# A change to a kernel

A Trainium2 kernel in raw Bass. Each change is traced through the code before it is run; then its result is given, and at the end why.

## The inputs

From the reference program:

~~~python
D_MODEL = 1024
BATCH = 1
SEQ = 256
DEPTH = 2
HEAD_DIM = 64
N_HEADS_TOTAL = D_MODEL // HEAD_DIM
N_SB_HEADS = N_HEADS_TOTAL // 4
DIL_GROUPS = ((128, 1), (512, 4), (2048, 16))
N_DIL_GROUPS = len(DIL_GROUPS)
HEADS_PER_GROUP = (N_HEADS_TOTAL - N_SB_HEADS) // N_DIL_GROUPS
N_DIL_HEADS = HEADS_PER_GROUP * N_DIL_GROUPS
D_DIL = N_DIL_HEADS * HEAD_DIM
D_DIL_OUT = HEADS_PER_GROUP * HEAD_DIM
D_SB = N_SB_HEADS * HEAD_DIM
D_IN = 3 * D_DIL + 3 * D_SB + 2 * D_MODEL
D_FF = 128 * ((8 * D_MODEL // 3 + 127) // 128)
ROPE_THETA = 500000.0
ROPE_DIM = HEAD_DIM // 4
Q_BLOCK = 128
RMS_EPS = 1e-6
ROPE_THETA_2 = 10000.0
NORM_EPS = 1e-6
NEG = -1e30
BRANCH_W = D_MODEL // 2
N_BRANCH = 4
NSA_HEADS = BRANCH_W // HEAD_DIM
NSA_KV = 2
NSA_R = NSA_HEADS // NSA_KV
CMP_LEN = 32
CMP_STRIDE = 16
CMP_HIDDEN = 256
SEL_LEN = 64
SEL_TOPK = 16
NSA_WINDOW = 512
SEL_Q_CHUNK = 32
FORCE_BONUS = 1e3
SWA_HEADS = BRANCH_W // HEAD_DIM
SWA_KV = 2
SWA_R = SWA_HEADS // SWA_KV
def setup_inputs(seed=0):
    out = dict(first_inputs(seed))
    for name, value in second_inputs(seed + 1).items():
        if name != "x":
            out[name + "_2"] = value
    return out
def setup_inputs(seed=0):
    import zlib
    import numpy as np
    out = dict(_drawn_inputs(seed))
    spreads = {}
    factors = {'swa_sinks_2': 5.754, 'conv_b_2': 4.17, 'conv_ln_b_2': 8.0, 'ffn_conv_b_2': 4.95}
    for name, (base, spread) in spreads.items():
        noise = np.random.default_rng([zlib.crc32(name.encode()), seed]).standard_normal(out[name].shape)
        drawn = base * np.exp(spread * noise) if base else spread * noise
        out[name] = jnp.asarray(drawn.astype(out[name].dtype))
    for name, factor in factors.items():
        out[name] = (out[name] * factor).astype(out[name].dtype)
    return out
~~~

## The kernel

This version passes the check below. Parts that the changes do not touch are left out, as marked.

~~~python
import numpy as np
import concourse.bass as bass
from concourse import mybir
from contextlib import ExitStack
F32 = mybir.dt.float32
F32R = mybir.dt.float32r
ALU = mybir.AluOpType
ACT = mybir.ActivationFunctionType
AX = mybir.AxisListType
P = 128
SEQ = 256
TT = SEQ // P
D = 1024
KC = D // P
DH = 64
FF = 2816
DEPTH = 2
EPS = 1e-6
BIG = 1e30
QSCALE = DH ** -0.5
ARENA = 12656
UNIT = 2048
UC = UNIT // KC
RING = 3
PAIRS = FF // UC
HALF = D // 2
# ... lines 27 to 39 left out
SWA_JOBS = NSA_H // 2
# ... lines 41 to 54 left out
BRC = 4
PAR_TILES = (16, 104, 96, 124, 124, 88, 88, 88, 88)
PAR_START = tuple(sum(PAR_TILES[:i]) for i in range(len(PAR_TILES)))
PAR_COLS = sum(PAR_TILES)
C_FFN1, C_MIX, C_FFN2, C_FINAL, C_MIXPRE, C_MIXPOST, C_FFNPRE, C_FFNPOST = 0, 16, 32, 48, 56, 72, 88, 104
C_CONVB, C_LNG, C_LNB, C_POOLS, C_POS = 120, 128, 136, 144, 152
C_CONVW = PAR_START[3]
# ... lines 62 to 68 stand in the diff
JOB_AT = 13
JOBS = SWA_JOBS + NSA_H
# ... lines 71 to 77 left out
BRANCH_ORDER = (2, 3, 1, 0)
FILLS = M2_W1 + NBR * 8
# ... lines 80 to 85 stand in the diff
BLK_STEPS = 8
SC_STEPS, SC_DEN = 4, 7
# ... lines 88 to 90 left out
def col_before(table, e):
    return sum(table[x] for x in COL_NORMS[:e])
# ... lines 93 to 150 left out
    return (np.eye(P, dtype=np.float32), np.ascontiguousarray(c1, np.float32), np.ascontiguousarray(c2, np.float32))
def hybrid_network(nc, A, ident_in, c1_in, c2_in, out):
    with ExitStack() as ctx:
        def sb(name, cols, dt=F32):
            return ctx.enter_context(nc.sbuf_tensor(name, [P, cols], dt))[:, :]
        def sem(name):
            return ctx.enter_context(nc.semaphore(name))
        def sems(name, n):
            return [sem(f"{name}{i}") for i in range(n)]
# ... lines 160 to 162 left out
        raw = view(sb("raw", RING * UNIT), s=RING, n=UNIT)
        whi = view(sb("whi", RING * UNIT, F32R), s=RING, n=UNIT)
        wlo = view(sb("wlo", RING * UNIT, F32R), s=RING, n=UNIT)
# ... lines 166 to 168 left out
        hhi = view(sb("hhi", KC * SEQ, F32R), c=KC, t=SEQ)
        phase(1)
        hlo = view(sb("hlo", KC * SEQ, F32R), c=KC, t=SEQ)
# ... lines 172 to 176 left out
        brhi = view(sb("brhi", 2 * BRC * SEQ, F32R), b=2, c=BRC, t=SEQ)
        phase(5)
        brlo = view(sb("brlo", 2 * BRC * SEQ, F32R), b=2, c=BRC, t=SEQ)
# ... lines 180 to 187 left out
        col_std, col_rec, col_tmp = (sb(n, 4) for n in ("col_std", "col_rec", "col_tmp"))
# ... lines 189 to 191 left out
        ones = sb("ones", P)
        consts = sb("consts", max(C1_N, C2_N))
        zeros = sb("zeros", 512, mybir.dt.bfloat16)
        eps_col = sb("eps_col", 1)
        gates = view(sb("gates", 16 * SEQ), c=16, t=SEQ)
        arena = sb("arena", ARENA)
        ps = ctx.enter_context(nc.psum_tensor("ps", [P, 8, 512], F32))[:, :, :]
        rstd_b = rstd[:, 0:SEQ]
# ... lines 200 to 205 left out
        xtok = view(arena[:, 0:TT * D], t=TT, n=D)
# ... lines 207 to 271 left out
        diag, diag1 = (view(x, t=TT, n=P) for x in (ssum, std[:, 0:SEQ]))
# ... lines 273 to 310 left out
        def bank(b, a=0, n=512):
            return ps[:, b, a:a + n]
        def banks(b, n):
            return ps.rearrange("p b n -> p (b n)")[:, b * 512:b * 512 + n]
        def par_col(c):
            return par[:, bass.ds(c, 1)]
        raw_ready = sems("raw_ready", RING)
# ... lines 318 to 325 stand in the diff
        x_turned, par_turned, par_ready, out_turned, out_copied_0, out_copied_1 = (
# ... lines 327 to 332 stand in the diff
        acc_done = sem("acc_done")
        gate_taken, act_done, scaled_done, up_taken, hid_hi, hid_ready = (
            sem(n) for n in ("gate_taken", "act_done", "scaled_done", "up_taken", "hid_hi", "hid_ready"))
        (unit_taken, rot_done, cos_done, sin_done, rope_done, s_half, s_done, s_taken, min_done, p_done, rec_done, p_normed,
         t_done, pt_taken, pv_done, ob_hi, ob_ready, gate_on, sb_z, sb_abs, sb_exp, sb_ln, sb_step, sb_after, sb_w,
         sb_wm, sb_pv, wp_done, gated, y_done, y_hi, y_ready) = (sem("m1_" + n) for n in (
# ... lines 339 to 341 left out
        (small_in, post_step, pad_zero, conv_first, conv_gate, conv_up,
# ... lines 343 to 346 left out
         pool_hi, pool_lo, gates_on, br_done, gated2, y2_done, y2_hi, y2_ready) = (sem("m2_" + n) for n in (
# ... lines 348 to 367 left out
        OUTPUTS = {1: (1, 0), 3: (1, 2), SWA_JOBS + 3: (1, 0), SWA_JOBS + 7: (1, 2)}
# ... lines 369 to 398 left out
            return f if f < 2 else 5 if f == 2 else (f - 3) % 2
        def bank2_free(f):
# ... lines 401 to 406 stand in the diff
                sp.wait_ge(lo_ready[slot], uses)
                sp.dma_start(raw[:, slot, 0:n].rearrange("p (k c) -> p k c", k=src.shape[1]), src) \
                    .then_inc(raw_ready[slot], 16)
            def block_of(w, l, r0, k, c0, n):
                return w.rearrange("l d c -> (l d) c")[bass.ds(l * w.shape[1] + r0, k * P), bass.ds(c0, n)] \
                    .rearrange("(k p) c -> p k c", p=P)
            def cols(w, l, c0, n=UC):
# ... lines 414 to 416 left out
            def ffn(l, uses, s0, w_gate, up0, w_up, w_down):
# ... lines 418 to 420 left out
                for p in range(1, PAIRS):
                    load(2, UNIT, uses(l, s0) + p - 1, cols(w_gate, l, p * UC))
                    if (l, s0, p) == (0, 0, 1) and uses is uses1:
                        for dst, src in par_loads:
                            sp.dma_start(dst, src).then_inc(par_in, 16)
                        sp.dma_start(consts[:, 0:C1_N], c1_in).then_inc(c1_in_s, 16)
                    load(0, UNIT, uses(l, s0) + p, cols(w_up, l, up0 + p * UC))
                    load(1, UNIT, uses(l, s0) + p, rows(w_down, l, (p - 1) * UC, UC // P))
                load(2, UNIT, uses(l, s0) + PAIRS - 1, rows(w_down, l, (PAIRS - 1) * UC, UC // P))
            def out_proj(l, uses, s, w):
                r = 0
                for k in OUT_CHUNKS:
# ... lines 433 to 442 stand in the diff
                for i in range(M1_PROJ):
                    load((s0 + i) % RING, UNIT, uses1(l, s0 + i), cols(A["w_in"], l, i * UC))
                for i, w in ((M1_PROJ, "w_proj_dil"), (M1_PROJ + 1, "w_proj_sb")):
                    load((s0 + i) % RING, UNIT, uses1(l, s0 + i), rows(A[w], l, 0, UNIT // D))
                out_proj(l, uses1, s0 + M1_OUT, A["w_out"])
                ffn(l, uses1, s0 + M1_END, A["ffn2_w_gate"], 0, A["ffn2_w_up"], A["ffn2_w_down"])
# ... lines 449 to 478 left out
            for n in range(2):
                half = slice(n * D // 2, (n + 1) * D // 2)
                sp.wait_ge(out_copied_1, n + 1)
                sp.dma_start(out[0, P:SEQ, half], otok[:, 1, half]).then_inc(out_s, 16)
            sp.wait_ge(out_s, 16 * 2 * TT)
        @block.tensor
        def _(pe):
# ... lines 486 to 491 left out
            def warm(n):
                for _ in range(n):
                    pe.matmul(bank(0), zeros[:, 0:P], zeros[:, :], start=True, stop=True, skip_group_check=True)
# ... lines 495 to 502 stand in the diff
                        c = k * UC + half * P
                        last = mm3(bank(b, half * SEQ, SEQ), whi[:, slot, c:c + P], wlo[:, slot, c:c + P], hhi[:, k, :],
                                   hlo[:, k, :], k == 0 and half == 0, k == KC - 1)
                    if k == KC - 1:
                        last.then_inc(used[slot], 1)
                for k in range(KC):
                    pe.wait_ge(h_ready, h_base + k + 1)
# ... lines 510 to 543 left out
            def project_tokens(slot, c0, n, width, o):
                for t in range(TT):
                    for k in range(KC):
                        c = k * width + c0
                        tok = slice(t * P, (t + 1) * P)
                        pe.matmul(o[:, t, :], hhi[:, k, tok], whi[:, slot, c:c + n], start=(k == 0), stop=False)
                        pe.matmul(o[:, t, :], hlo[:, k, tok], whi[:, slot, c:c + n], start=False, stop=False)
                        last = pe.matmul(o[:, t, :], hhi[:, k, tok], wlo[:, slot, c:c + n], start=False,
                                         stop=(k == KC - 1))
                return last
# ... lines 554 to 560 stand in the diff
                last.then_inc(stats_done, 1)
            def ffn(uses, f, start, odd, m=None):
                fp = f * PAIRS
# ... lines 564 to 581 left out
                        last.then_inc(used[slot], 1)
                start()
                for p in range(1, PAIRS):
                    if p >= 2:
                        pe.wait_ge(gate_taken, fp + p - 1)
                    if f == 0 and p == PAR_PAIR + 2:
                        pe.wait_ge(par_ready, len(PAR_TILES))
                    column_block(2, uses(0) + p - 1, gate_bank(p, odd))
# ... lines 590 to 595 stand in the diff
                pe.wait_ge(hid_ready, fp + PAIRS)
                down(2, uses(0) + PAIRS - 1, 0, False, True)
# ... lines 598 to 605 left out
            def out_proj(uses, s, y_ready, y_before, m=None):
                kc = 0
                for n in OUT_CHUNKS:
# ... lines 609 to 623 left out
                    if not final or m is None:
                        last.then_inc(used[slot], 1)
# ... lines 626 to 635 stand in the diff
                widened(post_event(m), (diag,))
                warm(WARM_POST)
            def pre_start(m, units, hn):
# ... lines 639 to 653 left out
            for t, done in ((0, x_in_0), (1, x_in_1)):
                pe.wait_ge(done, 16)
                for c in range(KC):
                    last = pe.transpose(bank(4 + c // 2, (c % 2) * SEQ + t * P, P), xtok[:, t, c * P:(c + 1) * P], ident)
                    if t == 1:
                        last.then_inc(x_turned, 1)
                if t == 0:
                    n = PAR_TILES[0]
                    pe.wait_ge(gain_in, 16)
# ... lines 663 to 811 left out
            def mixer2(l):
                hn = 3 * DEPTH + 2 * l
# ... lines 814 to 859 left out
                def times_v(j):
                    done = sum(x < j for x in OUTPUTS)
# ... lines 862 to 870 left out
                    first, final = j < SWA_JOBS, j < SWA_JOBS or kind == 1
# ... lines 872 to 1030 left out
            for c in range(KC):
                pe.wait_ge(x_updated, KC * X_EVENTS + c + 1 - KC)
# ... lines 1033 to 1037 left out
        def _(act):
            for t, done in ((0, x_in_0), (1, x_in_1)):
                act.dma_start(xtok[:, t, :], A["x"][0, t * P:(t + 1) * P, :]).then_inc(done, 16)
            act.dma_start(parrow[0:PAR_TILES[0], 0, :], chunks("norm_ffn1")).then_inc(gain_in, 16)
            def split_hi(slot, uses, n=UNIT):
                act.wait_ge(raw_ready[slot], 16 * uses + 16)
                act.wait_ge(used[slot], uses)
# ... lines 1045 to 1051 stand in the diff
            def enter_norm(n, gain):
                for c in range(KC):
                    act.wait_ge(x_updated, KC * n + c + 1)
                    h_high(par_col(gain + c), c)
                    norm_squares(n, c)
            def column_roots(e, src, n=0):
                act.wait_ge(col_sum, col_before(COL_SUMS, e + 1))
                act.activation(col_std[:, n:n + TT], src, ACT.Sqrt, bias=eps_col).then_inc(col_root, 1)
            def keep_wide(e):
                act.wait_ge(col_wide, e + 1)
                act.activation(rstd_b, bank(3, 0, SEQ), ACT.Copy).then_inc(col_kept, 1)
            def column_norm(e, x_event, gain, split):
                for c in range(KC):
                    act.wait_ge(x_updated, KC * x_event + c + 1)
# ... lines 1066 to 1068 left out
                    act.activation(sq[:, c % 4, :], xT[:, c, :], ACT.Square).then_inc(col_sq, 1)
# ... lines 1070 to 1075 left out
            def final_norm(split):
                act.wait_ge(fold_ready, 1)
                column_norm(0, 3 * DEPTH, fold, split)
                column_roots(0, bank(2, 0, 2 * TT).rearrange("p (t n) -> p t n", n=2)[:, :, 0])
                act.wait_ge(col_step, 3)
# ... lines 1081 to 1087 stand in the diff
                if n == 0:
                    first_norm()
# ... lines 1090 to 1096 stand in the diff
                    act.activation(act_out, gate_sb, ACT.Silu).then_inc(act_done, 1)
                def hidden_hi(p, buf):
                    act.wait_ge(up_taken, fp + p + 1)
                    act.activation(hidhi[:, buf, :, :], hidf, ACT.Copy).then_inc(hid_hi, 1)
                activate(0)
                split_hi(0, uses(0) + 1)
                hidden_hi(0, 0)
                for it in range(0, (PAIRS - 1) // 2):
                    for j in range(2):
                        p = it * 2 + (j + 1)
                        split_hi(1, uses(0) + p)
                        activate(p)
                        split_hi(2, uses(0) + p)
                        split_hi(0, uses(0) + p + 1)
                        hidden_hi(p, (j + 1) % 2)
                        if f == 0 and p == PAR_PAIR:
                            turned_par()
# ... lines 1114 to 1144 stand in the diff
                    s = s0 + i + 2
                    n = D if i + 2 in (M1_OUT, M1_OUT + 1) else UNIT
                    split_hi(s % RING, uses1(l, s), n)
                def probabilities(n):
                    pair, t = job1_of(n)
                    act.wait_ge(min_done, l * M1_JOBS + n + 1)
                    for i in range(2):
                        x = s1_of(pair, t)[:, i, :]
                        act.activation(x, x, ACT.Exp, bias=mn1[:, pair, t, i:i + 1], scale=-1.0,
                                       accum_out=den1[:, pair, t, i:i + 1]).then_inc(p_done, 1)
                def normalize(n):
                    pair, t = job1_of(n)
                    act.wait_ge(rec_done, l * M1_JOBS + n + 1)
                    for i in range(2):
                        x = s1_of(pair, t)[:, i, :]
                        act.activation(x, x, ACT.Copy, scale=rec1[:, pair, t, i:i + 1]).then_inc(p_normed, 1)
                def turned(n):
                    act.wait_ge(t_done, l * M1_TURNS + n + 1)
                    if n:
                        act.wait_ge(pv_done, l * M1_TURNS + n)
# ... lines 1165 to 1185 stand in the diff
                    for g in SB_GATES.get(i, ()):
                        gate_unit(l, g)
                    if i == SB_AT + 1:
# ... lines 1189 to 1191 left out
                        act.activation(sb_a, sb_a, ACT.Exp, scale=-1.0).then_inc(sb_exp, 1)
                        act.wait_ge(sb_exp, l + 1)
                        act.activation(sb_a, sb_a, ACT.Ln, bias=1.0).then_inc(sb_ln, 1)
                next_split(M1_PROJ)
                gate_unit(l, M1_PROJ - 1)
                for c in range(KC):
# ... lines 1198 to 1200 left out
                    act.activation(hhi[:, c, :], mixed1[:, c, :], ACT.Copy, scale=0.5).then_inc(y_hi, 1)
                for i in range(M1_PROJ + 2, M1_END):
                    next_split(i)
            def gate_unit(l, i):
                act.wait_ge(unit_taken, l * M1_PROJ + i + 1)
                part = gates[:, 2 * (i - M1_GATE):2 * (i - M1_GATE) + 2, :]
                act.activation(part, part, ACT.Tanh, scale=0.5).then_inc(gate_on, 1)
# ... lines 1208 to 1222 left out
            def ffn_conv(uses, l):
# ... lines 1224 to 1226 left out
                def last_tap(p, w):
                    act.wait_ge((gate_taken, up_taken)[w], fp + p + 1)
                    act.wait_ge(scaled_done, fp + p)
                    for c in range(2):
                        ch = C_FCONV + l * (4 * FCH) + w * (FCH // 2) + p * 2 + c
                        act.activation(conv2[:, w, c, :], pad2[:, w, c, 2:], ACT.Identity, scale=par_col(ch + 2 * FCH),
                                       bias=par_col(ch + 3 * FCH)).then_inc(conv_first, 1)
# ... lines 1234 to 1266 left out
            def mixer2(l):
                def next_split(i):
                    n = {M2_AG: KC * 24, M2_OUT: D, M2_OUT + 1: D}.get(i + 2, UNIT)
                    split_hi((i + 2) % RING, uses2(l, i + 2), n)
                def probabilities(j):
                    n = l * JOBS + j
                    b = j % 2
                    act.wait_ge(mn2_step, mn_steps(l, j + 1))
                    for i in range(2):
                        for t, part in ((0, slice(0, P)), (1, slice(P, 3 * P))):
                            x = s2[:, b, i, part]
                            act.activation(x, x, ACT.Exp, bias=mn2[:, b, t, i:i + 1], scale=-1.0,
                                           accum_out=den2[:, b, t, i:i + 1]).then_inc(p2_done, 1)
                    if j < SWA_JOBS:
                        act.activation(es[:, b, :, :], dsk[:, b, :, :], ACT.Exp).then_inc(p2_done, 1)
                def normalize(j):
                    act.wait_ge(rec2_done, rec_steps(l, j + 1))
                    for i in range(2):
                        for t, part in ((0, slice(0, P)), (1, slice(P, 3 * P))):
                            x = s2[:, j % 2, i, part]
                            act.activation(x, x, ACT.Copy, scale=rec2[:, j % 2, t, i:i + 1]).then_inc(p2_normed, 1)
# ... lines 1288 to 1309 left out
                for i in range(M2_OUT):
# ... lines 1311 to 1344 left out
                    if i == POOL_AT + 1:
                        act.wait_ge(pool_mm, l + 1)
                        for g in range(4):
                            act.activation(brhi[:, 0, g, :], bank(5 + g // 2, (g % 2) * SEQ, SEQ), ACT.Copy,
                                           scale=par_col(C_POOLS + BRC * l + g)).then_inc(pool_hi, 1)
# ... lines 1350 to 1370 left out
                    if i == LN_AT + 5:
                        act.wait_ge(ln_step, l * 3 + 2)
                        for c in range(BRC):
                            act.activation(silu_out[:, c, :], conv_acc[:, c, :], ACT.Silu, scale=par_col(C_LNG + BRC * l + c),
                                           bias=par_col(C_LNB + BRC * l + c)).then_inc(silu_done, 1)
# ... lines 1376 to 1393 left out
            for n in range(2):
                half = slice(n * D // 2, (n + 1) * D // 2)
                act.wait_ge(out_turned, n + 1)
                act.activation(otok[:, 0, half], bank(n), ACT.Copy).then_inc(out_copied_0, 1)
# ... lines 1398 to 1401 left out
        def _(pool):
            pool.memset(zeros, 0.0).then_inc(setup_done, 1)
            pool.memset(ones, 1.0 / D).then_inc(setup_done, 1)
            pool.memset(eps_col, EPS).then_inc(setup_done, 1)
            pool.memset(neg_ones, -1.0).then_inc(setup_done, 1)
            pool.memset(zero_col, 0.0).then_inc(setup_done, 1)
            def sum_squares(n):
                for c in range(1, KC):
                    pool.wait_ge(sq_ready, KC * n + c + 1)
                    if c > 1:
                        pool.wait_ge(ssum_step, n * (KC - 1) + c - 1)
                    pool.tensor_tensor(ssum, sq[:, 0, :] if c == 1 else ssum, sq[:, c % 4, :], ALU.add) \
# ... lines 1414 to 1427 stand in the diff
                ffn(2 * l + 1, 3 * l + 2)
            def zero(dst, done):
                column = zero_col.unsqueeze(2).broadcast_to(dst.shape)
                pool.tensor_tensor(dst, column, column, ALU.add).then_inc(done, 1)
            def ffn_conv(l):
                fp = (2 * DEPTH + l) * PAIRS
                pool.wait_ge(h_ready, KC * (3 * DEPTH + 2 + 2 * l))
# ... lines 1435 to 1441 left out
            def mixer2(l):
                pool.wait_ge(h_ready, KC * (3 * DEPTH + 1 + 2 * l))
# ... lines 1444 to 1450 left out
        def _(dve):
            def split_lo(slot, uses, n=UNIT):
                dve.wait_ge(hi_ready[slot], uses + 1)
                dve.tensor_tensor(wlo[:, slot, 0:n], raw[:, slot, 0:n], whi[:, slot, 0:n].bitcast(F32), ALU.subtract) \
                    .then_inc(lo_ready[slot], 1)
            def h_lo(hn, gain, c):
                dve.wait_ge(h_hi, KC * hn + c + 1)
# ... lines 1458 to 1466 stand in the diff
                else:
                    dve.wait_ge(used[done_slot], done_uses + 1)
                dve.scalar_tensor_tensor(xT[:, c, :], bank(4 + c // 2, (c % 2) * SEQ, SEQ), scale, xT[:, c, :],
                                         ALU.mult, ALU.add).then_inc(x_updated, 1)
            def ffn(uses, f, n):
# ... lines 1472 to 1485 left out
                def hidden_lo(p, buf):
                    dve.wait_ge(hid_hi, fp + p + 1)
                    dve.tensor_tensor(hidlo[:, buf, :, :], hidf.rearrange("p (c t) -> p c t", c=2),
                                      hidhi[:, buf, :, :].bitcast(F32), ALU.subtract).then_inc(hid_ready, 1)
# ... lines 1490 to 1503 left out
            def update_and_norm(a, slot, u, scale, hn, gain):
                for c in range(KC + 1):
                    if c < KC:
                        update(a, slot, u, scale, c)
                    if c >= 1:
                        h_lo(hn, gain, c - 1)
            def gains(at):
                return par[:, at:at + KC]
            def first_norm():
                def take(b):
# ... lines 1514 to 1538 stand in the diff
                return e + (4 if e else 0)
            def widen(rec, dst):
                return dve.scalar_tensor_tensor(dst, ident_two, float(D), rec.unsqueeze(2).broadcast_to([P, TT, P]), ALU.mult, ALU.mult)
            def column_rstd(e, rec):
                dve.wait_ge(col_root, roots_before(e) + 1)
                dve.reciprocal(rec, col_std[:, 0:TT]).then_inc(col_step, 1)
                dve.wait_ge(col_step, steps_before(e) + 1)
                widen(rec, diag).then_inc(col_diag, 1)
            def final_rstd():
                first, second, both = col_rec[:, 0:TT], col_rec[:, TT:2 * TT], rstd[:, SEQ:SEQ + TT]
                dve.wait_ge(col_root, 1)
                dve.reciprocal(first, col_std[:, 0:TT]).then_inc(col_step, 1)
                dve.wait_ge(col_step, 1)
                dve.tensor_tensor(col_tmp[:, 0:TT], bank(2, 0, 2 * TT).rearrange("p (t n) -> p t n", n=2)[:, :, 1], first, ALU.mult).then_inc(col_step, 1)
                dve.wait_ge(col_step, 2)
                dve.tensor_tensor(col_tmp[:, 0:TT], col_tmp[:, 0:TT], first, ALU.mult).then_inc(col_step, 1)
                widen(first, diag1)
                dve.wait_ge(col_root, 2)
                dve.reciprocal(second, col_std[:, TT:2 * TT]).then_inc(col_step, 1)
                dve.wait_ge(col_step, 4)
                dve.tensor_tensor(both, first, second, ALU.mult).then_inc(col_step, 1)
                dve.wait_ge(col_step, 5)
                widen(both, diag).then_inc(col_diag, 1)
                dve.wait_ge(col_kept, 1)
            def final_update(c):
                dve.scalar_tensor_tensor(xT[:, c, :], xT[:, c, :], par_col(C_FINAL + c), bank(3, SEQ, SEQ), ALU.mult, ALU.mult) \
                    .then_inc(x_updated, 1)
# ... lines 1566 to 1570 left out
            def mixer1(l):
                s0 = FFN_UNITS
                def next_split(i):
                    s = s0 + i + 2
                    n = D if i + 2 in (M1_OUT, M1_OUT + 1) else UNIT
                    split_lo(s % RING, uses1(l, s), n)
                def done(i):
                    dve.wait_ge(used[(s0 + i) % RING], uses1(l, s0 + i) + 1)
                def take(i):
                    done(i)
                    out2 = bank(bank1_of(i)).rearrange("p (c t) -> p c t", c=2)
                    if i < M1_V or M1_SBQ <= i <= M1_SBK:
                        c = 2 * i if i < M1_V else 2 * (i - 3)
                        scale = QSCALE if i < M1_K or i == M1_SBQ else 1.0
                        dve.scalar_tensor_tensor(qk[:, c:c + 2, :], out2, scale, rstd_over(2), ALU.mult, ALU.mult) \
                            .then_inc(unit_taken, 1)
                    elif i < M1_GATE:
                        c = (i - M1_V) * UC if i < M1_SBQ else (M1_SBQ - M1_V) * UC
                        dve.tensor_tensor(vtok[:, :, c:c + UC], out2,
                                          rstd[:, SEQ:SEQ + TT].unsqueeze(2).broadcast_to([P, TT, UC]), ALU.mult) \
                            .then_inc(unit_taken, 1)
                    else:
                        c = 2 * (i - M1_GATE)
                        dve.tensor_tensor(gates[:, c:c + 2, :], out2, rstd_over(2), ALU.mult).then_inc(unit_taken, 1)
# ... lines 1595 to 1605 left out
                def softmax(n):
                    pair, t = job1_of(n)
                    x = s1_of(pair, t)
                    if t:
                        src = banks(2, 2 * NG * SEQ).rearrange("p (i n) -> p i n", i=2)
                        mask = mask1.unsqueeze(1).broadcast_to([P, 2, NG * SEQ])
                    else:
                        src = ps[:, 2:4, 0:NG * P]
                        mask = mask0.unsqueeze(1).broadcast_to([P, 2, NG * P])
                    dve.wait_ge(s_done, l * M1_JOBS + n + 1)
                    dve.scalar_tensor_tensor(x, src, -1.0, mask, ALU.mult, ALU.add).then_inc(s_taken, 1)
                    dve.wait_ge(s_taken, l * M1_JOBS + n + 1)
                    dve.tensor_reduce(mn1[:, pair, t, :], x, AX.X, ALU.min).then_inc(min_done, 1)
                def denominators(n):
                    pair, t = job1_of(n)
                    dve.wait_ge(p_done, (l * M1_JOBS + n + 1) * 2)
                    dve.reciprocal(rec1[:, pair, t, :], den1[:, pair, t, :]).then_inc(rec_done, 1)
                def masked(dst, src):
                    for a, m, w in ((0, past0, SEQ), (SBH * SEQ, past1, P)):
                        d, s = (x[:, a:a + SBH * w].rearrange("p (h t) -> p h t", h=SBH) for x in (dst, src))
# ... lines 1626 to 1636 stand in the diff
                        dve.wait_ge(sb_step, l * SB_STEPS + 1)
                        masked(sb_a, sb_b)
                        dve.wait_ge(sb_step, l * SB_STEPS + 3)
                        dve.tensor_tensor(sb_b, banks(2, SBN), sb_b, ALU.subtract).then_inc(sb_step, 1)
# ... lines 1641 to 1654 stand in the diff
                                          brhi[:, 0, 2:4, :].bitcast(F32), ALU.subtract).then_inc(ob_ready, 1)
# ... lines 1656 to 1663 stand in the diff
                def y_lo(c):
                    dve.wait_ge(y_hi, l * KC + c + 1)
                    dve.scalar_tensor_tensor(hlo[:, c, :], mixed1[:, c, :], 0.5, hhi[:, c, :].bitcast(F32), ALU.mult,
                                             ALU.subtract).then_inc(y_ready, 1)
# ... lines 1668 to 1718 left out
            def ffn_conv(uses, l):
# ... lines 1720 to 1724 left out
                def take(p, w, slot, u):
                    dve.wait_ge(used[slot], u + 1)
                    dve.wait_ge(conv_first, (cp + p) * 4)
                    dve.wait_ge((conv_gate, conv_up)[w], (cp + p) * 4)
                    b = 1 if w else gate_bank(p, 2)
                    dve.tensor_tensor(pad2[:, w, :, 2:], bank(b).rearrange("p (c t) -> p c t", c=2), rstd_over(2), ALU.mult) \
                        .then_inc((gate_taken, up_taken)[w], 1)
                def taps(p, w):
                    done = (conv_gate, conv_up)[w]
# ... lines 1734 to 1776 left out
            def mixer2(l):
                two = lambda x: x.rearrange("p (c t) -> p c t", c=2)
                rstd_t = rstd[:, SEQ:SEQ + TT]
                def next_split(i):
                    n = {M2_AG: KC * 24, M2_OUT: D, M2_OUT + 1: D}.get(i + 2, UNIT)
                    split_lo((i + 2) % RING, uses2(l, i + 2), n)
                def done(i):
                    dve.wait_ge(used[i % RING], uses2(l, i) + 1)
                def take(i):
# ... lines 1786 to 1798 left out
                    scale = None
                    if i < M2_CONV:
                        dst, scale = qa[:, 2 * i:2 * i + 2, :], QSCALE
# ... lines 1802 to 1811 left out
                    elif M2_DQ <= i < M2_POOL:
                        c = 2 * (i - M2_DQ)
                        dst, scale = dqr[:, c:c + 2, :], QSCALE
# ... lines 1815 to 1860 left out
                def softmax(j):
                    n = l * JOBS + j
                    b = j % 2
                    dve.wait_ge(s2_done, n + 1)
                    if j >= 2:
                        dve.wait_ge(t2_done, n - 1)
                    dve.scalar_tensor_tensor(s2[:, b, :, :], ps[:, 2:4, 0:3 * P], -1.0, window if j < SWA_JOBS else causal,
                                             ALU.mult, ALU.add).then_inc(s2_taken, 1)
                    dve.wait_ge(s2_taken, n + 1)
                    m = mn_steps(l, j)
                    dve.tensor_reduce(mn2[:, b, 0, :], s2[:, b, :, 0:P], AX.X, ALU.min).then_inc(mn2_step, 1)
                    dve.tensor_reduce(mn2[:, b, 1, :], s2[:, b, :, P:], AX.X, ALU.min).then_inc(mn2_step, 1)
                    if j < SWA_JOBS:
                        dve.wait_ge(sinks_negated, l + 1)
                        sinks = neg_sinks[:, 2 * j:2 * j + 2].unsqueeze(1).broadcast_to([P, TT, 2])
                        dve.wait_ge(mn2_step, m + 2)
                        dve.tensor_tensor(mn2[:, b, :, :], mn2[:, b, :, :], sinks, ALU.min).then_inc(mn2_step, 1)
                        dve.wait_ge(mn2_step, m + 3)
                        dve.tensor_tensor(dsk[:, b, :, :], mn2[:, b, :, :], sinks, ALU.subtract).then_inc(mn2_step, 1)
                def denominators(j):
                    n = l * JOBS + j
                    b = j % 2
                    r = rec_steps(l, j)
                    if j < SWA_JOBS:
                        dve.wait_ge(p2_done, p_steps(l, j + 1))
                        dve.tensor_tensor(den2[:, b, :, :], den2[:, b, :, :], es[:, b, :, :], ALU.add).then_inc(rec2_done, 1)
                        dve.wait_ge(rec2_done, r + 1)
                        dve.reciprocal(rec2[:, b, :, :], den2[:, b, :, :]).then_inc(rec2_done, 1)
                    else:
                        c, kind = job_of(j)
                        dve.wait_ge(p2_done, p_steps(l, j + 1))
                        dve.reciprocal(rec2[:, b, :, :], den2[:, b, :, :]).then_inc(rec2_done, 1)
                        dve.wait_ge(rec2_done, r + 1)
                        gate = ga.rearrange("p t (b h) -> p t b h", b=3)[:, :, 1 + kind, 2 * c:2 * c + 2]
                        dve.tensor_tensor(rec2[:, b, :, :], rec2[:, b, :, :], gate, ALU.mult).then_inc(rec2_done, 1)
# ... lines 1896 to 2108 left out
~~~

## The check

Each version is built for the chip and then run in the instruction-level simulator with its race detector on. The run must end, and the outputs must be finite and agree with the reference within bounds. A version can fail by a data race, a semaphore race, a deadlock, NaN or inf, wrong values, a read of memory that it has not written, or a refusal by the build. The simulator fills memory that was never written with NaN and refuses most reads of bytes that still belong to an earlier tile.

## Change 1, to the kernel above

~~~diff
--- before.py
+++ after.py
@@ -62,7 +62,7 @@
 C_FCONV = PAR_START[5]
 FCH = 2 * FF // P
 SCORES_AT = {7: 0, 8: 1, 9: 2, 10: 3}
-TURNS_AT = {10: 0, 11: 1, 12: 2, 13: 3, 14: 4, 15: 5}
+TURNS_AT = {11: 0, 12: 1, 13: 2, 14: 3, 15: 4, 16: 5}
 M1_JOBS, M1_TURNS = len(SCORES_AT), len(TURNS_AT)
 SB_AT = 13
 SB_GATES = {14: (12, 13), 17: (14, 15, 16), 18: (17,), 19: (18,)}
@@ -80,6 +80,7 @@
 SB_STEPS = 5
 N_SETUP = 5
 ENTER_LAG = 3
+FIRST_LAG = 4
 WARM_START, WARM_ROOT, WARM_POST = 9, 4, 8
 PAR_PAIR = 5
 N_SMALL = 5
@@ -318,8 +319,9 @@
         hi_ready = sems("hi_ready", RING)
         lo_ready = sems("lo_ready", RING)
         used = sems("used", RING)
-        x_in_0, x_in_1, gain_in, first_in, first_hi, first_lo = (
-            sem(n) for n in ("x_in_0", "x_in_1", "gain_in", "first_in", "first_hi", "first_lo"))
+        x_in_0, x_in_1, gain_in, first_hi, first_lo = (
+            sem(n) for n in ("x_in_0", "x_in_1", "gain_in", "first_hi", "first_lo"))
+        first_in = sems("first_in", 3)
         par_in, ident_in_s, c1_in_s, c2_in_s, out_s = (sem(n) for n in ("par_in", "ident_in", "c1_in", "c2_in", "out_s"))
         fold_ready, col_sq, col_sum, col_root, col_step, col_diag, col_wide, col_kept = (
             sem(n) for n in ("fold_ready", "col_sq", "col_sum", "col_root", "col_step", "col_diag", "col_wide", "col_kept"))
@@ -327,6 +329,8 @@
             sem(n) for n in ("x_turned", "par_turned", "par_ready", "out_turned", "out_copied_0", "out_copied_1"))
         setup_done = sem("setup_done")
         x_updated = sem("x_updated")
+        first_sq, first_root, first_rec, first_diag, first_wide, first_kept = (
+            sem(n) for n in ("first_sq", "first_root", "first_rec", "first_diag", "first_wide", "first_kept"))
         h_hi, h_ready = sem("h_hi"), sem("h_ready")
         sq_ready, ssum_step, stats_done, std_done, rstd_ready = (
             sem(n) for n in ("sq_ready", "ssum_step", "stats_done", "std_done", "rstd_ready"))
@@ -401,6 +405,7 @@
             return 0 if f < 3 else f - 2 if f < 5 else f - 1
         def gate_bank(p, odd):
             return odd if p % 2 else 0
+        FIRST_PARTS = ((0, 1, first_in[0]), (1, 2, first_in[1]), (2, KC // 2, first_in[2]))
         @block.sync
         def _(sp):
             def load(slot, n, uses, src):
@@ -433,10 +438,9 @@
                     load(s % RING, k * D, uses(l, s), rows(w, l, r, k))
                     s, r = s + 1, r + k * P
             sp.dma_start(ident, ident_in).then_inc(ident_in_s, 16)
-            for n, done in ((0, first_in), (1, raw_ready[0])):
-                k = KC // 2
-                sp.dma_start(raw[:, 0, n * UNIT // 2:(n + 1) * UNIT // 2].rearrange("p (k c) -> p k c", k=k),
-                             block_of(A["ffn1_w_gate"], 0, n * HALF, k, 0, UC)).then_inc(done, 16)
+            for a, b, done in (*FIRST_PARTS, (KC // 2, KC, raw_ready[0])):
+                sp.dma_start(raw[:, 0, a * UC:b * UC].rearrange("p (k c) -> p k c", k=b - a),
+                             block_of(A["ffn1_w_gate"], 0, a * P, b - a, 0, UC)).then_inc(done, 16)
             for l in range(0, DEPTH):
                 ffn(l, uses1, 0, A["ffn1_w_gate"], 0, A["ffn1_w_up"], A["ffn1_w_down"])
                 s0 = FFN_UNITS
@@ -495,8 +499,8 @@
             def enter(units, h_base, lag, after_k, after, first=False):
                 def chunk(b, k):
                     slot, uses = units[b]
-                    if first and b == 0 and k == 0:
-                        pe.wait_ge(first_lo, 1)
+                    if first and b == 0 and k < KC // 2:
+                        pe.wait_ge(first_lo, sum(a <= k for a, _, _ in FIRST_PARTS))
                     elif k == (KC // 2 if first and b == 0 else 0):
                         unit_ready(slot, uses)
                     for half in range(2):
@@ -554,7 +558,7 @@
             def acc(c):
                 return bank(4 + c // 2, (c % 2) * SEQ, SEQ)
             def norm_stats(n):
-                pe.wait_ge(ssum_step, (n + 1) * (KC - 1))
+                pe.wait_ge(ssum_step, n * (KC - 1))
                 pe.matmul(bank(2, 0, SEQ), ones, ssum, start=True, stop=True)
                 for t in range(TT):
                     last = pe.matmul(bank(2, SEQ + t, 1), ssum[:, t * P:(t + 1) * P], ones[:, 0:1], start=True, stop=True)
@@ -590,6 +594,10 @@
                     pe.wait_ge(up_taken, fp + p)
                     column_block(0, uses(0) + p, 1)
                     pe.wait_ge(hid_ready, fp + p)
+                    if f == 0 and p == 1:
+                        pe.wait_ge(x_updated, KC)
+                    if f == 0 and p == 2:
+                        pe.wait_ge(first_kept, 1)
                     if f == 0 and p == PAR_PAIR:
                         turn_par()
                     down(1, uses(0) + p, (p - 1) % 2, p == 1, False)
@@ -626,10 +634,12 @@
                     s, kc = s + 1, kc + n
             def plain_start(units, hn, first=False):
                 if first:
-                    enter(units, KC * hn, KC, lambda k: None, lambda: None, True)
-                    norm_stats(hn)
+                    enter(units, KC * hn, FIRST_LAG, lambda k: None, first_rstd, True)
                 else:
                     enter(units, KC * hn, ENTER_LAG, lambda k: None, lambda: norm_stats(hn))
+            def first_rstd():
+                pe.wait_ge(first_diag, 1)
+                pe.matmul(bank(3, 0, SEQ), ones, diag.rearrange("p t n -> p (t n)"), start=True, stop=True).then_inc(first_wide, 1)
             def post_end(m):
                 post_sums(m, KC // 2 - 1)
                 warm(WARM_ROOT)
@@ -1045,7 +1055,7 @@
                 act.activation(whi[:, slot, 0:n], raw[:, slot, 0:n], ACT.Copy).then_inc(hi_ready[slot], 1)
             def norm_squares(n, c):
                 if c >= 4:
-                    act.wait_ge(ssum_step, n * (KC - 1) + max(1, c - 4))
+                    act.wait_ge(ssum_step, (n - 1) * (KC - 1) + max(1, c - 4))
                 act.activation(sq[:, c % 4, :], xT[:, c, :], ACT.Square).then_inc(sq_ready, 1)
             def h_high(gain, c):
                 act.activation(hhi[:, c, :], xT[:, c, :], ACT.Copy, scale=gain).then_inc(h_hi, 1)
@@ -1081,7 +1091,7 @@
                 act.activation(col_std[:, TT:2 * TT], col_tmp[:, 0:TT], ACT.Sqrt, bias=eps_col).then_inc(col_root, 1)
                 keep_wide(0)
             def norm_std(n):
-                act.wait_ge(stats_done, n + 1)
+                act.wait_ge(stats_done, n)
                 act.activation(std, bank(2, 0, SEQ + TT), ACT.Sqrt, bias=eps_col).then_inc(std_done, 1)
             def ffn(uses, f, n, gain):
                 fp = f * PAIRS
@@ -1090,7 +1100,11 @@
                 else:
                     enter_norm(n, gain)
                 split_hi(2, uses(0))
-                norm_std(n)
+                if n == 0:
+                    act.wait_ge(first_wide, 1)
+                    act.activation(rstd_b, bank(3, 0, SEQ), ACT.Copy).then_inc(first_kept, 1)
+                else:
+                    norm_std(n)
                 def activate(p):
                     act.wait_ge(gate_taken, fp + p + 1)
                     act.wait_ge(scaled_done, fp + p)
@@ -1114,31 +1128,45 @@
                 split_hi(1, uses(0) + PAIRS)
             def first_norm():
                 def high(c):
-                    act.wait_ge(x_updated, c + 1)
-                    h_high(par_col(C_FFN1 + c), c)
+                    act.wait_ge(x_turned, c + 1)
+                    act.activation(hhi[:, c, :], bank(4 + c // 2, (c % 2) * SEQ, SEQ), ACT.Copy, scale=par_col(C_FFN1 + c)) \
+                        .then_inc(h_hi, 1)
+                def first_part(n):
+                    a, b, loaded = FIRST_PARTS[n]
+                    act.wait_ge(loaded, 16)
+                    act.activation(whi[:, 0, a * UC:b * UC], raw[:, 0, a * UC:b * UC], ACT.Copy).then_inc(first_hi, 1)
+                def squares(t):
+                    act.wait_ge((x_in_0, x_in_1)[t], 16)
+                    act.activation(gates[:, 4 * t:4 * t + 4, :].rearrange("p c t -> p (c t)"), xtok[:, t, :], ACT.Square,
+                                   accum_out=col_tmp[:, t:t + 1]).then_inc(first_sq, 1)
+                squares(0)
                 act.wait_ge(par_turned, 1)
                 act.activation(par[:, 0:PAR_TILES[0]], bank(2, 0, PAR_TILES[0]), ACT.Copy).then_inc(par_ready, 1)
                 act.wait_ge(par_ready, 1)
+                first_part(0)
                 high(0)
+                first_part(1)
                 high(1)
-                act.wait_ge(first_in, 16)
-                act.activation(whi[:, 0, 0:UNIT // 2], raw[:, 0, 0:UNIT // 2], ACT.Copy).then_inc(first_hi, 1)
-                for c in range(2, 6):
-                    high(c)
+                first_part(2)
+                high(2)
+                high(3)
                 act.wait_ge(raw_ready[0], 16)
                 act.activation(whi[:, 0, UNIT // 2:], raw[:, 0, UNIT // 2:], ACT.Copy).then_inc(hi_ready[0], 1)
+                high(4)
+                split_hi(1, 0)
+                high(5)
                 high(6)
                 high(7)
-                split_hi(1, 0)
-                for c in range(KC):
-                    norm_squares(0, c)
+                squares(1)
+                act.wait_ge(first_sq, 2)
+                act.activation(col_std[:, 0:TT], col_tmp[:, 0:TT], ACT.Sqrt, scale=1.0 / D, bias=eps_col).then_inc(first_root, 1)
             def turned_par():
                 for i, n in enumerate(PAR_TILES[1:]):
                     act.wait_ge(par_turned, 2 + i // 4)
                     at = PAR_START[i + 1]
                     act.activation(par[:, at:at + n], bank(2 + i // 4, (i % 4) * P, n), ACT.Copy).then_inc(par_ready, 1)
             act.wait_ge(setup_done, N_SETUP)
-            act.activation(col_tmp[:, 2:3], eps_col, ACT.Copy)
+            act.activation(col_tmp[:, 2:3], eps_col, ACT.Sqrt)
             def mixer1(l):
                 s0 = FFN_UNITS
                 def next_split(i):
@@ -1165,21 +1193,21 @@
                     act.activation(pt1, ps[:, 5:7, 0:3 * P], ACT.Copy).then_inc(pt_taken, 1)
                 enter_norm(3 * l + 1, C_MIX + KC * l)
                 for i in range(M1_PROJ):
-                    if i - 2 in SCORES_AT:
-                        normalize(SCORES_AT[i - 2])
+                    next_split(i)
+                    if i == 0:
+                        norm_std(3 * l + 1)
                     if i - 1 in TURNS_AT:
                         turned(TURNS_AT[i - 1])
-                    if i == SB_AT + 4:
+                    if i - 3 in SCORES_AT:
+                        normalize(SCORES_AT[i - 3])
+                    if i == SB_AT + 5:
                         act.wait_ge(pv_done, (l + 1) * M1_TURNS)
                         act.activation(brhi[:, 0, 0:2, :], bank(7), ACT.Copy).then_inc(ob_hi, 1)
                     if i == SB_AT + 6:
                         act.wait_ge(sb_pv, l + 1)
                         act.activation(brhi[:, 0, 2:4, :], bank(5), ACT.Copy).then_inc(ob_hi, 1)
-                    next_split(i)
-                    if i == 0:
-                        norm_std(3 * l + 1)
-                    if i - 1 in SCORES_AT:
-                        probabilities(SCORES_AT[i - 1])
+                    if i - 2 in SCORES_AT:
+                        probabilities(SCORES_AT[i - 2])
                     if i == SB_AT + 4:
                         act.wait_ge(sb_step, l * SB_STEPS + 5)
                         act.activation(sb_b, sb_b, ACT.Exp).then_inc(sb_w, 1)
@@ -1414,14 +1442,17 @@
                         .then_inc(ssum_step, 1)
             def ffn(f, n):
                 fp = f * PAIRS
-                sum_squares(n)
+                if n:
+                    sum_squares(n - 1)
+                else:
+                    pool.wait_ge(first_kept, 1)
                 for p in range(0, PAIRS):
                     pool.wait_ge(act_done, fp + p + 1)
                     pool.wait_ge(up_taken, fp + p)
                     pool.tensor_tensor(scaled.rearrange("p (c t) -> p c t", c=2), act_out.rearrange("p (c t) -> p c t", c=2),
                                        rstd_over(2), ALU.mult).then_inc(scaled_done, 1)
             def mixer1(l):
-                sum_squares(3 * l + 1)
+                sum_squares(3 * l)
             for l in range(0, DEPTH):
                 ffn(2 * l, 3 * l)
                 mixer1(l)
@@ -1458,9 +1489,12 @@
                 dve.scalar_tensor_tensor(hlo[:, c, :], xT[:, c, :], gain[:, c:c + 1], hhi[:, c, :].bitcast(F32),
                                          ALU.mult, ALU.subtract).then_inc(h_ready, 1)
             def norm_rstd(n):
-                dve.wait_ge(std_done, n + 1)
+                if n == 0:
+                    dve.wait_ge(first_kept, 1)
+                    return
+                dve.wait_ge(std_done, n)
                 dve.reciprocal(rstd, std).then_inc(rstd_ready, 1)
-                dve.wait_ge(rstd_ready, n + 1)
+                dve.wait_ge(rstd_ready, n)
             def update(a, done_slot, done_uses, scale, c):
                 if c < KC - 2:
                     dve.wait_ge(acc_done, a * (KC // 2 - 1) + c // 2 + 1)
@@ -1514,25 +1548,36 @@
                     dve.wait_ge(x_turned, 2 * b + 2)
                     dve.tensor_copy(xT[:, 2 * b:2 * b + 2, :], bank(4 + b).rearrange("p (c t) -> p c t", c=2)).then_inc(x_updated, 2)
                 def low(c):
-                    h_lo(0, gains(C_FFN1), c)
-                take(0)
-                take(1)
+                    dve.wait_ge(h_hi, c + 1)
+                    dve.scalar_tensor_tensor(hlo[:, c, :], bank(4 + c // 2, (c % 2) * SEQ, SEQ), par_col(C_FFN1 + c),
+                                             hhi[:, c, :].bitcast(F32), ALU.mult, ALU.subtract).then_inc(h_ready, 1)
+                def first_part(n):
+                    a, b, _ = FIRST_PARTS[n]
+                    x = slice(a * UC, b * UC)
+                    dve.wait_ge(first_hi, n + 1)
+                    dve.tensor_tensor(wlo[:, 0, x], raw[:, 0, x], whi[:, 0, x].bitcast(F32), ALU.subtract).then_inc(first_lo, 1)
                 dve.wait_ge(par_ready, 1)
+                first_part(0)
                 low(0)
+                first_part(1)
                 low(1)
-                dve.wait_ge(first_hi, 1)
-                h = UNIT // 2
-                dve.tensor_tensor(wlo[:, 0, 0:h], raw[:, 0, 0:h], whi[:, 0, 0:h].bitcast(F32), ALU.subtract).then_inc(first_lo, 1)
-                take(2)
+                first_part(2)
                 low(2)
                 low(3)
-                take(3)
-                low(4)
+                h = UNIT // 2
                 dve.wait_ge(hi_ready[0], 1)
                 dve.tensor_tensor(wlo[:, 0, h:], raw[:, 0, h:], whi[:, 0, h:].bitcast(F32), ALU.subtract).then_inc(lo_ready[0], 1)
-                for c in range(5, KC):
-                    low(c)
+                low(4)
                 split_lo(1, 0)
+                low(5)
+                low(6)
+                low(7)
+                dve.wait_ge(first_root, 1)
+                dve.reciprocal(col_rec[:, 0:TT], col_std[:, 0:TT]).then_inc(first_rec, 1)
+                dve.wait_ge(first_rec, 1)
+                widen(col_rec[:, 0:TT], diag).then_inc(first_diag, 1)
+                for b in range(KC // 2):
+                    take(b)
             def roots_before(e):
                 return e + (1 if e else 0)
             def steps_before(e):
@@ -1626,11 +1671,13 @@
                         dve.tensor_tensor(d, s, m, ALU.mult).then_inc(sb_step, 1)
                 dve.wait_ge(c1_in_s, 16)
                 for i in range(M1_PROJ):
+                    if i - 3 in SCORES_AT:
+                        denominators(SCORES_AT[i - 3])
+                    if i - 1 in SCORES_AT:
+                        softmax(SCORES_AT[i - 1])
                     next_split(i)
                     if i == 0:
                         norm_rstd(3 * l + 1)
-                    if i - 1 in SCORES_AT:
-                        softmax(SCORES_AT[i - 1])
                     if i == SB_AT + 2:
                         dve.wait_ge(sb_ln, l + 1)
                         dve.scalar_tensor_tensor(sb_b, banks(2, SBN), 0.0, sb_a, ALU.max, ALU.add).then_inc(sb_step, 1)
@@ -1641,14 +1688,14 @@
                     if i == SB_AT + 4:
                         dve.wait_ge(sb_after, l + 1)
                         dve.tensor_tensor(sb_b, banks(2, SBN), sb_b, ALU.add).then_inc(sb_step, 1)
-                        dve.wait_ge(ob_hi, 2 * l + 1)
-                        dve.tensor_tensor(brlo[:, 0, 0:2, :], bank(7).rearrange("p (c t) -> p c t", c=2),
-                                          brhi[:, 0, 0:2, :].bitcast(F32), ALU.subtract).then_inc(ob_ready, 1)
                     if i == SB_AT + 5:
                         dve.wait_ge(sb_w, l + 1)
                         for a, m, w in ((0, past0, SEQ), (SBH * SEQ, past1, P)):
                             x = sb_b[:, a:a + SBH * w].rearrange("p (h t) -> p h t", h=SBH)
                             dve.tensor_tensor(x, x, m, ALU.mult).then_inc(sb_wm, 1)
+                        dve.wait_ge(ob_hi, 2 * l + 1)
+                        dve.tensor_tensor(brlo[:, 0, 0:2, :], bank(7).rearrange("p (c t) -> p c t", c=2),
+                                          brhi[:, 0, 0:2, :].bitcast(F32), ALU.subtract).then_inc(ob_ready, 1)
                     if i == SB_AT + 6:
                         dve.wait_ge(ob_hi, 2 * l + 2)
                         dve.tensor_tensor(brlo[:, 0, 2:4, :], bank(5).rearrange("p (c t) -> p c t", c=2),
@@ -1656,8 +1703,6 @@
                     take(i)
                     if 1 <= i <= M1_V:
                         rope(i - 1)
-                    if i - 1 in SCORES_AT:
-                        denominators(SCORES_AT[i - 1])
                 next_split(M1_PROJ)
                 dve.wait_ge(gate_on, (l + 1) * (M1_PROJ - M1_GATE))
                 tmp = m1["ropes"].rearrange("p (c t) -> p c t", c=2)
~~~

### Trace

1. Hunks, in order.
   - TURNS_AT: keys move from 10..15 to 11..16.
   - FIRST_LAG = 4 is new. `first_in` becomes three semaphores, and six `first_*` semaphores are new.
   - FIRST_PARTS and the SP loads: slot 0 arrives as chunks 0, 1, 2-3 and 4-7.
   - PE `chunk`: graded waits on `first_lo`. `norm_stats` waits one norm less.
   - PE `ffn`: waits on `x_updated` and `first_kept` at p = 1 and p = 2.
   - PE `plain_start`/`first_rstd`: lag 4, and a ones-by-diag matmul into bank 3.
   - ACT: `norm_squares` and `norm_std` renumbered; `first_norm` reads banks 4..7; squares come from `xtok` into `gates` and `col_tmp`; rstd is copied from bank 3.
   - ACT `mixer1`: turns, normalize, probabilities and the bank 7 copy are rescheduled.
   - Pool: `sum_squares` renumbered, with a `first_kept` wait at n = 0.
   - DVE: `norm_rstd` renumbered; `low` reads PSUM; `take` moves to the end; `mixer1` is rescheduled.

2. Weight parts. The ranges are columns 0..255, 256..511, 512..1023 and 1024..2047. ACT waits 16 on each part's own semaphore and raises `first_hi` to 1, 2, 3. DVE waits n+1 and raises `first_lo`. PE waits `sum(a <= k ...)`: k=0 gives 1, k=1 gives 2, k=2 and k=3 give 3. At k=4 `unit_ready` takes the last half. Every chunk is written before PE reads it.

3. Can lag 4 lock up? If the second block starts about k=4, it needs `lo_ready[1]`. DVE does `split_lo(1, 0)` after low(4), and ACT does `split_hi(1, 0)` after high(4). Neither waits for PE work beyond the transposes. `first_diag` needs ACT `squares(1)`, the root and DVE `widen`, again with no later PE step. The rest of `enter` is left out; the printed waits form no cycle.

4. Statistics numbering. Norm 1 now uses `sq_ready` 1..8, `ssum_step` 1..7, `stats_done` 1, `std_done` 1 and `rstd_ready` 1.
   - ACT at c=4 waits `(1-1)*7 + 1 = 1`; that first sum has consumed squares 0 and 1. At c=7 it waits 3, which consumed square 3.
   - Pool `sum_squares(0)` waits sq_ready c+1, and PE `norm_stats(1)` waits 7. For norm 3 (l=1), Pool runs `sum_squares(2)`, PE waits 21 and DVE waits 3. All agree.

5. First rstd values. `col_tmp[:, 0:2]` holds sums over 1024 values, the root has scale 1/D, and DVE takes the reciprocal. `widen` multiplies by D and the ones hold 1/D, so bank 3 holds rstd by token. `gates[:, 4*t:4*t+4, :]` is 1024 columns, equal to one xtok row. ACT waits `first_sq` 2 before reading its accumulators. The diag is in `ssum`; Pool waits `first_kept` before reusing it. `rstd[:, SEQ:]` is not written for n=0, and the printed FFN uses only `rstd_over(2)`.

6. Banks 4..7 against the down projection. At p=1 PE waits `x_updated >= 8`, and four `take` calls add 2 each. That wait stands before `down(1, ...)`, so it closes this overlap even though the takes moved late.

7. Banks 4..7 during the transposes. PE writes chunk c, t=1 at `bank(4 + c // 2, (c % 2) * SEQ + t * P, P)` and increments x_turned. For c=0 that is bank 4, columns 128..255; for c=1 it is bank 4, columns 384..511. ACT `high(0)` waits `x_turned, c + 1`, which is 1, and reads bank 4, columns 0..255. Does anything hold it until chunk 1 is turned? `par_turned` 1 is raised around the t=0 pass, and `first_in[0]` is a DMA. Neither waits for x_turned 2. So PE may write bank 4 while ACT reads it. The same holds for c=2, 4 and 6 on banks 5, 6 and 7, where later waits also do not ask for the odd chunk. The old reader waited `2 * b + 2`, so both halves were finished. The Trainium skill's PSUM page says disjoint columns of one bank and quadrant still collide and must be guarded by bank.

8. The two readers. DVE `low(0)` waits `h_hi` 1 and reads bank 4; ACT then does first_part(1) and `high(1)`, which reads bank 4 too. No wait on h_ready or DVE progress stands before high(1). DVE low(2) and ACT high(3) have the same relation on bank 5, with no ACT work between high(2) and high(3), so they can run side by side. The PSUM page counts ACT reads against DVE reads as collisions as well. Before, `take` alone read these banks and the splits worked from xT in SBUF.

9. Bank 3. PE writes it at `first_wide`; ACT copies it only after `split_hi(2, uses(0))`. PE's p=1 gate goes to `gate_bank(1, odd)`, with no gate_taken wait and before the new waits at p=1 and p=2. Its weights need only slot 2, whose hi part precedes the copy on ACT. If odd is 3, the write is unordered with the copy, unless DVE puts `norm_rstd` before `split_lo(2)`. The value of odd and that DVE order are left out, so this remains a second suspicion, not a finding.

10. mixer1 schedule. Job 0 (key 7): DVE softmax at i=8, ACT probabilities at 9, DVE denominators at 10, ACT normalize at 10, PE turn at 11, ACT turned at 12. Job 3 (key 10): 11, 12, 13, 13. The last turn is at 16 and its ACT copy at 17. At 18 ACT waits for all six `pv_done` and copies bank 7; DVE does `sb_wm` before waiting on `ob_hi`, so PE's sb_pv can go on. Probabilities precede denominators, which precede normalize, each fed by an earlier or same trip with no backward wait. Aliases of the score buffers are left out.

11. xtok reads. ACT's `squares(1)` is a new late reader of the arena. DVE's later FFN writes come after `first_root`, which follows the squares on ACT. Pool waits first_kept. That closes it.

12. Weighing. The arithmetic, the counts and the mixer reshuffle hold. The first thing met is PSUM access during the first transposes: PE writing one half of a bank while ACT reads the other, then ACT and DVE reading one bank without order. The possible bank 3 overlap is of the same class. Whether the detector works by bank is the main uncertainty. The forecast is a data race in the form of a PSUM bank conflict.

Verdict before the run: it fails with a data race (chance of passing: 40 in 100).

### Result

The version failed with a data race.

~~~text
PsumBankConflict: PSUM bank conflict (core 0): Activation READ(ps) and the earlier PE WRITE(ps) both use PSUM bank 4, partitions 0-31, and nothing orders them: the earlier instruction is PE instruction #20 and engine Activation is only synchronized with PE instructions through #19.
Prior Instruction I-803 :  PE Matmult out=[dt.float32@ps_set+2432:[[4096, 128], [1, 128]]] in=[dt.float32@ident_set:[[128, 128], [1, 128]], dt.float32@arena_set+1152:[[12656, 128], [1, 128]]] start_tensor_calc=True stop_tensor_calc=True is_transpose=True tile_size=(128, 128) tile_position=(0, 0)  update:S[x_turned]++1
Current Instruction I-19263 : ACT Activation wait:S[x_turned]>=1 out=[dt.float32r@hhi_set:[[2048, 128], [1, 256]]] in=[dt.float32@ps_set+2048:[[4096, 128], [1, 256]], 0, dt.float32@par_set:[[816, 128], [1, 1]], 0] func=ActivationFunctionType.Copy  update:S[h_hi]++1
~~~

## Trying a fix

Step 7 found this: PE #20 is chunk 1's turn at `ps_set+2432`, while ACT's `x_turned>=1` covers only #19. Await the pair. Step 8's ACT/DVE reads need `h_hi` by pair; step 9's likely bank 3 overlap needs `first_kept` before the p=1 gate.

~~~diff
--- before.py
+++ after.py
@@ -589,4 +589,6 @@
                     if p >= 2:
                         pe.wait_ge(gate_taken, fp + p - 1)
+                    if f == 0 and p == 1:
+                        pe.wait_ge(first_kept, 1)
                     if f == 0 and p == PAR_PAIR + 2:
                         pe.wait_ge(par_ready, len(PAR_TILES))
@@ -597,6 +599,4 @@
                     if f == 0 and p == 1:
                         pe.wait_ge(x_updated, KC)
-                    if f == 0 and p == 2:
-                        pe.wait_ge(first_kept, 1)
                     if f == 0 and p == PAR_PAIR:
                         turn_par()
@@ -1129,5 +1129,5 @@
             def first_norm():
                 def high(c):
-                    act.wait_ge(x_turned, c + 1)
+                    act.wait_ge(x_turned, 2 * (c // 2) + 2)
                     act.activation(hhi[:, c, :], bank(4 + c // 2, (c % 2) * SEQ, SEQ), ACT.Copy, scale=par_col(C_FFN1 + c)) \
                         .then_inc(h_hi, 1)
@@ -1549,5 +1549,5 @@
                     dve.tensor_copy(xT[:, 2 * b:2 * b + 2, :], bank(4 + b).rearrange("p (c t) -> p c t", c=2)).then_inc(x_updated, 2)
                 def low(c):
-                    dve.wait_ge(h_hi, c + 1)
+                    dve.wait_ge(h_hi, 2 * (c // 2) + 2)
                     dve.scalar_tensor_tensor(hlo[:, c, :], bank(4 + c // 2, (c % 2) * SEQ, SEQ), par_col(C_FFN1 + c),
                                              hhi[:, c, :].bitcast(F32), ALU.mult, ALU.subtract).then_inc(h_ready, 1)
~~~

ACT now reads banks 4 to 7 only after both chunks of a bank are turned, and DVE reads a bank only after ACT's second read of it. ACT never waits for DVE there, so no cycle arises. The moved wait needs only `first_wide`, already issued by then, and slot 2's load. The risk is a hidden fault in left-out aliases or in the rescheduled `mixer1`, where score buffers and banks 2, 3 and 7 are shared. Chance of passing: 70 in 100.

The patched version passed the check.

The run confirms that the printed check passes with all three orders in place; the patched version was not run on a chip. Only the bank 4 wait answers a shown message. The `h_hi` and `first_kept` hunks were not tested alone, and the latter guesses at `odd` and the DVE order. The patch cures the fault and gives up `high(c)` before its partner's turn, and `low(c)` beside the partner's `high`.

## Why change 1 failed

The rule that decides the case is that two engines on one PSUM bank and quadrant must be ordered, even where their columns differ. It stands in the Trainium skill's PSUM page, by which a real overlap on trn2 raises `PSUM_COLLISION` and can corrupt the read; the kernel was not run there. Before the change `2 * b + 2` in `take` protected these banks, while ACT and `h_lo` read `xT`.

The trace in hindsight. Step 7 decided it and holds. Its placing of `par_turned` 1, step 3's view of `enter`, step 10's PE turn at 11 and step 11's arena aliases rest on left-out lines.

The results settle that the detector compares banks, the doubt in step 12. They do not settle steps 8 and 9: the failing run stopped earlier, and the patched version has neither overlap, since `low` waits for both `high` reads and `first_kept` is waited for before `column_block(2, uses(0) + p - 1, gate_bank(p, odd))`. Whether step 9 was a real fault depends on `odd` and the unseen DVE order.

To carry over. When a change makes another engine read PSUM directly and one bank holds two chunks, check that every other engine's access to that bank and quadrant, reads included, is ordered before or after the new read. A wait that covers only the chunk being read does not order the write of the other chunk.
